# A change to a kernel

A Trainium2 kernel in raw Bass. Each change is traced through the code before it is run; then its result is given, and at the end why.

## The inputs

From the reference program:

~~~python
D_MODEL = 1024
BATCH = 1
SEQ = 2048
DEPTH = 1
DEC_BATCH = 1
DEC_SEQ = 64
PAST_LEN = 256
CHUNK = 64
N_META = 16
HEAD_DIM = 64
SWA_HEADS = 8
SWA_KV_HEADS = 2
SWA_GROUP = SWA_HEADS // SWA_KV_HEADS
WINDOW = 128
WINDOW_CHUNKS = WINDOW // CHUNK
DIFF_HEADS = 4
DIFF_V_DIM = 2 * HEAD_DIM
SWA_Q_W = SWA_HEADS * HEAD_DIM
SWA_KV_W = SWA_KV_HEADS * HEAD_DIM
DIFF_QK_W = DIFF_HEADS * 2 * HEAD_DIM
DIFF_V_W = DIFF_HEADS * DIFF_V_DIM
PROJ_W = SWA_Q_W + 2 * SWA_KV_W + 2 * DIFF_QK_W + DIFF_V_W
MIX_W = SWA_Q_W + DIFF_V_W
D_FF = -(-8 * D_MODEL // (3 * 256)) * 256
ROPE_THETA = 10000.0
NORM_EPS = 1e-6
Q_BLOCK = 128
ATTN_SCALE = HEAD_DIM ** -0.5
kernel_name = 'hymba_swa_sink_diff_attn_stream_step'
_drawn_inputs = setup_inputs
def setup_inputs(seed: int = 0) -> dict:
    key = jax.random.key(seed)
    ks = jax.random.split(key, 24)
    nrm = jax.random.normal
    f32 = jnp.float32
    swa_rows = min(WINDOW, PAST_LEN)
    return {
        'x_prompt': nrm(ks[0], (BATCH, SEQ, D_MODEL), f32),
        'x_sample': nrm(ks[1], (DEC_BATCH, DEC_SEQ, D_MODEL), f32),
        'cache_swa_k': nrm(ks[2], (DEPTH, DEC_BATCH, N_META + swa_rows, SWA_KV_HEADS, HEAD_DIM), f32),
        'cache_swa_v': nrm(ks[3], (DEPTH, DEC_BATCH, N_META + swa_rows, SWA_KV_HEADS, HEAD_DIM), f32),
        'cache_diff_k': nrm(ks[4], (DEPTH, DEC_BATCH, N_META + PAST_LEN, DIFF_HEADS, 2, HEAD_DIM), f32),
        'cache_diff_v': nrm(ks[5], (DEPTH, DEC_BATCH, N_META + PAST_LEN, DIFF_HEADS, DIFF_V_DIM), f32),
        'meta_tokens': nrm(ks[6], (N_META, D_MODEL), f32),
        'norm_mix_g': 1.0 + 0.02 * nrm(ks[7], (DEPTH, D_MODEL), f32),
        'w_in': nrm(ks[8], (DEPTH, D_MODEL, PROJ_W), f32) * D_MODEL ** -0.5,
        'attn_sinks': 0.5 * nrm(ks[9], (DEPTH, SWA_HEADS), f32),
        'lambda_q1': 0.1 * nrm(ks[10], (DEPTH, HEAD_DIM), f32),
        'lambda_k1': 0.1 * nrm(ks[11], (DEPTH, HEAD_DIM), f32),
        'lambda_q2': 0.1 * nrm(ks[12], (DEPTH, HEAD_DIM), f32),
        'lambda_k2': 0.1 * nrm(ks[13], (DEPTH, HEAD_DIM), f32),
        'subln_g': 1.0 + 0.02 * nrm(ks[14], (DEPTH, DIFF_V_DIM), f32),
        'w_out': nrm(ks[15], (DEPTH, MIX_W, D_MODEL), f32) * MIX_W ** -0.5,
        'norm_ffn_g': 1.0 + 0.02 * nrm(ks[16], (DEPTH, D_MODEL), f32),
        'w_gate': nrm(ks[17], (DEPTH, D_MODEL, D_FF), f32) * D_MODEL ** -0.5,
        'w_up': nrm(ks[18], (DEPTH, D_MODEL, D_FF), f32) * D_MODEL ** -0.5,
        'w_down': nrm(ks[19], (DEPTH, D_FF, D_MODEL), f32) * D_FF ** -0.5,
        'final_norm_g': 1.0 + 0.02 * nrm(ks[20], (D_MODEL,), f32),
    }
def setup_inputs(seed=0):
    import zlib
    import numpy as np
    out = dict(_drawn_inputs(seed))
    spreads = {}
    factors = {'attn_sinks': 26.12,
     'lambda_q1': 8.0,
     'subln_g': 5.259,
     'norm_ffn_g': 4.312,
     'final_norm_g': 8.667}
    for name, (base, spread) in spreads.items():
        noise = np.random.default_rng([zlib.crc32(name.encode()), seed]).standard_normal(out[name].shape)
        drawn = base * np.exp(spread * noise) if base else spread * noise
        out[name] = __import__('jax').numpy.asarray(drawn.astype(out[name].dtype))
    for name, factor in factors.items():
        out[name] = (out[name] * factor).astype(out[name].dtype)
    return out
~~~

## The kernel

This version passes the check below. Parts that the changes do not touch are left out, as marked.

~~~python
import math
from contextlib import ExitStack
import numpy as np
import concourse.bass as bass
from concourse import mybir
f32 = mybir.dt.float32
f16 = mybir.dt.float16
bf16 = mybir.dt.bfloat16
i32 = mybir.dt.int32
ACT = mybir.ActivationFunctionType
ALU = mybir.AluOpType
AX = mybir.AxisListType
RMAX = bass.bass_isa.ReduceOp.max
P = 128
D = 1024
# ... lines 16 to 21 left out
HS = 8
KVS = 2
GRP = HS // KVS
HDIF = 4
HC = 2 * HDIF
# ... lines 27 to 29 left out
CH = 64
EPS = 1e-6
PROJ = 2304
NT = SEQ // P
# ... lines 34 to 40 left out
NKT = NT + 4
VW = VD + 1
WCH = 1408
class Prog:
    def __init__(self, nc, dram, ctx):
        self.nc, self.dram, self.ctx, self.sems = nc, dram, ctx, []
    def sb(self, name, shape, dt, ctx=None):
        return (ctx or self.ctx).enter_context(self.nc.sbuf_tensor(name, shape, dt))
    def ps(self, name, shape, dt, ctx):
        return ctx.enter_context(self.nc.psum_tensor(name, shape, dt))
    def sem(self, name):
# ... lines 52 to 57 left out
class Chain:
    def __init__(self, eng, sem, start=0):
        self.eng, self.sem, self.n = eng, sem, start
    def __call__(self, ins):
        self.n += 1
        ins.then_inc(self.sem, 1)
        self.eng.wait_ge(self.sem, self.n)
# ... lines 65 to 78 left out
def phase_weights_in(g, W32, WH, WL):
    nc, dram = g.nc, g.dram
    with ExitStack() as ctx:
# ... lines 82 to 88 left out
        small_in, cache_in = (g.sem(n) for n in ("w0_small_in", "w0_cache_in"))
        max_local, max_all, dve_step = (g.sem(n) for n in ("w0_max_local", "w0_max_all", "w0_dve_step"))
        scales_ok, hi_ok, lam_dot, lam_exp = (g.sem(n) for n in ("w0_scales", "w0_hi", "w0_lam_dot", "w0_lam_exp"))
        col = lambda c: SC[:, c:c + 1]
        with nc.Block() as block:
            @block.sync
            def _(sp):
# ... lines 96 to 101 left out
                at = 0
# ... lines 103 to 114 left out
            def _(dve):
                link = Chain(dve, dve_step)
                dve.wait_ge(small_in, 48)
                for n in range(2):
                    link(nc.vector.tensor_tensor(LP[:, n, :], LV[:, 2 * n, :], LV[:, 2 * n + 1, :], ALU.mult))
                    nc.vector.tensor_reduce(col(S_L1 + n), LP[:, n, :], AX.X, ALU.add).then_inc(lam_dot, 1)
# ... lines 121 to 129 left out
                nc.vector.tensor_reduce(col(S_MXW), MK[:, :], AX.X, ALU.max).then_inc(max_local, 1)
# ... lines 131 to 159 left out
def phase_project(g, WH, WL, K1, VH, VL, MW):
    nc, dram = g.nc, g.dram
    with ExitStack() as ctx:
        X = [g.sb(f"x_tile{n}", [P, D], f32, ctx) for n in range(2)]
# ... lines 164 to 177 left out
        s = g.sem
# ... lines 179 to 182 left out
        z_ok, rot_mul, rot_add, v_ok, stored = s("p1_z"), s("p1_rot_mul"), s("p1_rot_add"), s("p1_v"), s("p1_stored")
# ... lines 184 to 189 left out
        with nc.Block() as block:
            @block.sync
            def _(sp):
                def reg(x):
                    return x if isinstance(x, int) else sp.snap(x)
                def load(i, b):
# ... lines 196 to 200 left out
                    sp.dma_start(X[b][:, :], dram["x"][bass.ds(row, P), :]).then_inc(x_in[b], 16)
                    sp.dma_start(CS[b][:, :], dram["cos_sin"][bass.ds(row, P), :]).then_inc(x_in[b], 16)
                def store(i, last):
                    row, row_kv, n_rot, n_v = (reg(x) for x in (i * P, META + i * P, 5 * i + 5, 3 * i + 3))
                    sp.wait_ge(rot_add, n_rot)
                    sp.sem_inc(sp_turns, 1)
                    sp.wait_ge(v_ok, n_v)
                    sp.dma_start(g.scr[bass.ds(row, P), :], Z[:, 0:SCR]).then_inc(stored, 16)
                    if not last:
                        sp.dma_start(dram["p_diff_k"][bass.ds(row_kv, P), :], Z[:, C_KD:C_VD]).then_inc(stored, 16)
                        sp.dma_start(dram["p_diff_v"][bass.ds(row_kv, P), :], Z[:, C_VD:PROJ]).then_inc(stored, 16)
                        return
                    m = slice(DEC, DEC + META)
                    for name, a, b in (("diff_k", C_KD, C_VD), ("diff_v", C_VD, PROJ)):
                        sp.dma_start(dram[f"s_{name}"], Z[0:DEC, a:b]).then_inc(stored, 16)
                        sp.dma_start(dram[f"p_{name}"][0:META, :], Z[m, a:b]).then_inc(stored, 16)
                    for name, a, b in (("swa_k", C_KA, C_VA), ("swa_v", C_VA, C_QD)):
                        sp.dma_start(dram[f"p_{name}"][0:META, :], Z[m, a:b]).then_inc(stored, 16)
                        sp.dma_start(dram[f"s_{name}"][META + WIN - DEC:META + WIN, :], Z[0:DEC, a:b]).then_inc(stored, 16)
                load(0, 0)
                def step(i, b, first, last):
# ... lines 222 to 224 left out
                    for w in range(3):
                        n = (b + w) % 2
                        at, used = reg(i * WCH), reg(3 * i + w - 1)
                        if not (first and w == 0):
                            sp.wait_ge(scanned, used)
                        sp.dma_start(WS[n][:, :], scan[w][:, bass.ds(at, WCH)]).then_inc(ws_in[n], 16)
                    store(i, False)
                row_tiles(sp, step)
                sp.wait_ge(stored, STORES * NT + 16 * 9)
                for n, (at, rows) in enumerate(((0, P), (P, P), (2 * P, META))):
                    sp.wait_ge(kv_hi, NTT + n)
                    sp.wait_ge(kv_lo, NTT + n)
                    for name, a, b in (("cache_diff_k", C_KD, C_VD), ("cache_diff_v", C_VD, PROJ)):
                        src = dram[name].rearrange("a b r h c d -> (a b r) (h c d)" if name[-1] == "k"
                                                   else "a b r h d -> (a b r) (h d)")
                        sp.dma_start(Z[0:rows, a:b], src[at:at + rows, :]).then_inc(cache_in, 16)
                n = 0
                for name, c in (("swa_k", C_KA), ("swa_v", C_VA)):
                    sp.dma_start(dram[f"p_{name}"][META:META + WIN, :],
                                 g.scr[SEQ - WIN:SEQ, c:c + KVS * HD]).then_inc(stored, 16)
                    old = dram[f"cache_{name}"].rearrange("a b r h d -> (a b r) (h d)")
                    sp.dma_start(dram[f"s_{name}"][0:META, :], old[0:META, :]).then_inc(stored, 16)
                    sp.dma_start(dram[f"s_{name}"][META:META + WIN - DEC, :],
                                 old[META + DEC:META + WIN, :]).then_inc(stored, 16)
                    n += 3
                sp.wait_ge(stored, STORES * NT + 16 * (9 + n))
# ... lines 251 to 275 left out
            def _(dve):
# ... lines 277 to 318 left out
                def step(i, b, first, last):
                    if not last:
                        norm_lo(i + 1, 1 - b)
                    if not first:
                        dve.wait_ge(stored, STORES * i)
# ... lines 324 to 343 left out
            def _(act):
                def norm_hi(i, b):
# ... lines 346 to 351 left out
                    nc.scalar.activation(NH[:, :], X[b][:, :], ACT.Copy, scale=ST[:, 3:4]).then_inc(hi_ok, 1)
# ... lines 353 to 357 left out
                def values(i, k):
                    lo, hi = {1: (C_VA, C_QD), 4: (C_VD, 1920), 5: (1920, PROJ)}[k]
                    act.wait_ge(z_ok, 6 * i + k + 1)
                    if k < 5:
                        act.wait_ge(rot_mul, 5 * i + k + 1)
                    nc.scalar.activation(Z[:, lo:hi], ZP[k % 3][:, lo - 384 * k:hi - 384 * k], ACT.Copy,
                                         scale=col(S_ZI)).then_inc(v_ok, 1)
# ... lines 365 to 375 left out
                def step(i, b, first, last):
                    if not last:
                        norm_hi(i + 1, 1 - b)
                    if not first:
                        act.wait_ge(stored, STORES * i)
# ... lines 381 to 401 left out
            def _(pe):
# ... lines 403 to 434 left out
                def step(i, b, first, last):
# ... lines 436 to 446 left out
                    pe.sem_inc(tile_done, 1)
# ... lines 448 to 453 left out
    before = {0: {0: 1, 1: 1, 2: 2}, 1: {0: 2, 1: 3, 2: 3}}[b][w]
# ... lines 455 to 462 left out
def phase_window(g):
    nc, dram = g.nc, g.dram
    with ExitStack() as ctx:
# ... lines 466 to 487 left out
        TQ = g.ps("wqT_ps", [P, HS * P], f16, ctx)
# ... lines 489 to 493 left out
        s = lambda n: g.sem("w_" + n)
# ... lines 495 to 499 left out
        mx_ok, red_ok, m_ok, m_step, sx_ok, ex_ok = (s(n) for n in ("max_ps", "reduced", "max", "max_step", "sx", "ex"))
        s_ok, e_ok, ph_ok, pl_ok, av_ok, o_out, n_step = (
            s(n) for n in ("scores", "exp", "p_hi", "p_lo", "av", "o_out", "norm_step"))
        stored = [s("stored0"), s("stored1")]
# ... lines 504 to 513 left out
        with nc.Block() as block:
            @block.sync
            def _(sp):
# ... lines 517 to 523 left out
                def load(i, b):
# ... lines 525 to 527 left out
                    sp.dma_start(QF[b][:, :], g.scr[bass.ds(row, P), 0:C_KA]).then_inc(q_in[b], 16)
                load(0, 0)
                def store(i, b):
                    row = i * P if isinstance(i, int) else sp.snap(i * P)
                    sp.wait_ge(o_out, 2 * i + 2)
                    sp.dma_start(g.mix[bass.ds(row, P), 0:HS * HD], AO[b][:, :]).then_inc(stored[b], 16)
# ... lines 534 to 540 left out
                sp.wait_ge(stored[0], 16 * (NT // 2 + 1))
                sp.wait_ge(stored[1], 16 * (NT // 2))
            @block.gpsimd
            def _(pool):
# ... lines 545 to 553 left out
                def dup(i):
                    pool.wait_ge(qh_ok, i + 1)
                    pool.sem_inc(turns, 1)
                    nc.gpsimd.tensor_copy(QH[:, :, HD:P], QH[:, :, 0:HD]).then_inc(qd_ok, 1)
                def p_hi(i, u, first):
                    v = slice(0, HD) if u % 3 == 1 else slice(0, P)
                    pool.wait_ge(e_ok, 6 * i + u + 1)
                    if not first:
                        pool.wait_ge(av_ok, 6 * i + u - 5)
                    pool.sem_inc(turns, 1)
# ... lines 564 to 577 left out
            def _(dve):
# ... lines 579 to 597 left out
                def maxima(i, b):
                    for r in range(4):
                        dve.wait_ge(mx_ok, 4 * i + r + 1)
                        v = MP[r % 2][:, 0:416].rearrange("p (h n) -> p h n", h=2)
                        nc.vector.tensor_reduce(MX[0:HD, 2 * r:2 * r + 2], v[0:HD, :, 0:144], AX.X, ALU.max)
                        nc.vector.tensor_reduce(MX[HD:P, 2 * r:2 * r + 2], v[HD:P, :, 64:208], AX.X, ALU.max).then_inc(red_ok, 1)
                    dve.wait_ge(red_ok, 4 * i + 4)
# ... lines 605 to 614 left out
                def sink_args(i, b):
                    if not isinstance(i, int) or i > 1:
                        dve.wait_ge(o_out, 2 * i - 2)
                    nc.vector.tensor_tensor(SX[b][:, 0, :], MU[:, 1, :], MU[:, 2, :], ALU.subtract)
                    nc.vector.tensor_tensor(SX[b][:, 1, :], SINK[:, :], MU[:, 2, :], ALU.subtract).then_inc(sx_ok, 1)
                def p_lo(i, u):
                    v = slice(0, HD) if u % 3 == 1 else slice(0, P)
                    dve.wait_ge(ph_ok, 6 * i + u + 1)
                    nc.vector.tensor_tensor(PL[u][:, :, v], PF[u][:, :, v], PH[u][:, :, v], ALU.subtract).then_inc(pl_ok, 1)
                def normalise(i, b, j, first):
                    n0 = 6 * i + 3 * j
                    dve.wait_ge(av_ok, n0 + 3)
                    dve.wait_ge(ex_ok, i + 1)
                    if not first:
                        dve.wait_ge(stored[b], 16 * ((i - b) // 2))
                    h = slice(GRP * j, GRP * j + GRP)
                    O = OP[j][:, 0:GRP * SVW].rearrange("p (h e) -> p h e", h=GRP)
                    steps = 3 * (2 * i + j)
                    nc.vector.tensor_tensor(DN[:, 0, :].unsqueeze(2), O[:, :, HD:SVW], SX[b][:, 0, h].unsqueeze(2), ALU.mult).then_inc(d_step, 1)
                    dve.wait_ge(d_step, steps + 1)
                    nc.vector.tensor_tensor(DN[:, 1, :], DN[:, 0, :], SX[b][:, 1, h], ALU.add).then_inc(d_step, 1)
                    dve.wait_ge(d_step, steps + 2)
                    nc.vector.reciprocal(DN[:, 2, :], DN[:, 1, :]).then_inc(d_step, 1)
                    dve.wait_ge(d_step, steps + 3)
                    nc.vector.scalar_tensor_tensor(DN[:, 3, :], DN[:, 2, :], col(S_AI), SX[b][:, 0, h], ALU.mult, ALU.mult).then_inc(f_step, 1)
                    dve.wait_ge(f_step, 2 * i + j + 1)
                    nc.vector.tensor_tensor(AO[b][:, GRP * j * HD:GRP * (j + 1) * HD].rearrange("p (h d) -> p h d", h=GRP),
                                            O[:, :, 0:HD], DN[:, 3, :].unsqueeze(2).broadcast_to([P, GRP, HD]),
                                            ALU.mult).then_inc(o_out, 1)
# ... lines 644 to 671 left out
            def _(act):
# ... lines 673 to 679 left out
                for j in range(KVS):
                    for n, (a, b) in enumerate(((0, 8), (8, 16), (16, NW))):
                        act.wait_ge(kt_ok, 3 * j + n + 1)
                        nc.scalar.activation(SK[:, j, a * P:b * P], TQ[:, 0:(b - a) * P], ACT.Copy).then_inc(kt_out, 1)
# ... lines 684 to 690 left out
                def q1T_out(i, b):
                    act.wait_ge(t1_ok, i + 1)
                    nc.scalar.activation(Q1[b][:, :, :], TQ[:, :].rearrange("p (h n) -> p h n", h=HS), ACT.Copy).then_inc(q1_out, 1)
                def q2T_out(i, b):
                    act.wait_ge(t2_ok, i + 1)
                    nc.scalar.activation(Q2[b][:, :, :], TQ[0:HD + 2, :].rearrange("p (h n) -> p h n", h=HS), ACT.Copy).then_inc(q2_out, 1)
# ... lines 697 to 699 left out
                def exps(i, u, first):
                    S = SP[u % 3][:, :].rearrange("p (h n) -> p h n", h=GRP)
                    act.wait_ge(s_ok, 6 * i + u + 1)
                    if not first:
                        act.wait_ge(pl_ok, 6 * i + u - 5)
# ... lines 705 to 709 left out
                    last.then_inc(e_ok, 1)
# ... lines 711 to 732 left out
            def _(pe):
# ... lines 734 to 755 left out
                def row_max(i, b):
                    own, before, meta = key_tiles(i)
                    pe.wait_ge(q1_out, i + 1)
                    for r in range(4):
                        if not (isinstance(i, int) and i == 0 and r == 0):
                            pe.wait_ge(red_ok, 4 * i + r - 1)
                        for n in range(2):
                            h, o = 2 * r + n, 208 * n
                            k = SK[:, h // GRP, :]
                            for a, w, c in ((0, HD, before * P + HD), (HD, META, meta * P + HD), (HD + META, P, own * P)):
                                last = nc.tensor.matmul(MP[r % 2][:, o + a:o + a + w], Q1[b][:, h, :], k[:, bass.ds(c, w)],
                                                        start=True, stop=True)
                        last.then_inc(mx_ok, 1)
                def scores(i, b, u, first):
                    j = u // 3
                    if not first:
                        pe.wait_ge(e_ok, 6 * i + u - 2)
                    if u == 0:
                        pe.wait_ge(q2_out, i + 1)
                    t = unit_tile(i, u)
                    h = slice(GRP * j, GRP * j + GRP)
                    nc.tensor.matmul(SP[u % 3][:, :], SK[:, j, bass.ds(t * P, P)], Q1[b][:, h, :], start=True, stop=False)
                    nc.tensor.matmul(SP[u % 3][:, :], SK2[:, j, bass.ds(t * P, P)], Q2[b][:, h, :],
                                     start=False, stop=True).then_inc(s_ok, 1)
                def values(i, u, first):
                    j = u // 3
                    pe.wait_ge(pl_ok, 6 * i + u + 1)
                    if u % 3 == 0 and not first:
                        pe.wait_ge(o_out, 2 * i + j - 1)
                    t = unit_tile(i, u)
                    for h in range(GRP):
                        out = OP[j][:, h * SVW:(h + 1) * SVW]
                        lead = u % 3 == 0 and h == 0
                        nc.tensor.matmul(out, PH[u][:, h, :], vt(SVH, t, j), start=lead, stop=False, skip_group_check=True)
                        nc.tensor.matmul(out, PH[u][:, h, :], vt(SVL, t, j), start=False, stop=False, skip_group_check=True)
                        last = nc.tensor.matmul(out, PL[u][:, h, :], vt(SVH, t, j), start=False, stop=u % 3 == 2,
                                                skip_group_check=True)
                    last.then_inc(av_ok, 1)
# ... lines 794 to 797 left out
                scores(0, 0, 0, True)
                scores(0, 0, 1, True)
                def step(i, b, first, last):
                    for u in range(6):
# ... lines 802 to 807 left out
                        if u < 4:
                            scores(i, b, u + 2, first and u + 2 < 3)
                        elif not last:
                            scores(i + 1, 1 - b, u - 4, False)
                        values(i, u, first)
                row_tiles(pe, step)
class Stage:
    def __init__(self, n, unit_base, piece_base, store_base):
        self.n, self.unit_base, self.piece_base, self.store_base = n, unit_base, piece_base, store_base
        rows, every = slice(0, P), slice(0, 4 * P)
        if n < NT // 4:
# ... lines 819 to 822 left out
            self.units += [(t0 + j, f"diag{j}", j, ((slice(0, CH), slice(0, (4 - j) * P)),
                                                    (slice(CH, P), slice(CH, (4 - j) * P)))) for j in range(4)]
            self.pieces = []
            for q in range(4):
# ... lines 827 to 829 left out
                at = 0
                for m in range(k - 1):
                    w = min(512, others - at)
                    self.pieces.append((q, m, [(at, w)], w, w))
                    at += w
                self.pieces.append((q, k - 1, [(TS * P + DEC, META), (at, keys - at)], META + keys - at - CH,
                                    META + keys - at))
# ... lines 837 to 841 left out
                          (NT + 3, "cached", 0, ((slice(0, META), c),)), (TS, "new", 0, ((slice(0, DEC), c),))]
            self.pieces = [(0, 0, [((NT + 1) * P, PAST + META), (TS * P, DEC)], PAST + META + DEC, PAST + META + DEC)]
            self.slots = [1]
        self.U, self.NP = len(self.units), len(self.pieces)
    def cols(self, u):
# ... lines 847 to 853 stand in the diff
        ub, pb, sb_ = ub + HC * st.U, pb + HC * st.NP, sb_ + HDIF
    with ExitStack() as ctx:
        K2 = g.sb("kT_hi_max", [HD + 2, HC, NKT * P], f16, ctx)
        QF = g.sb("dq_rows", [P, 4, HC * HD], f32, ctx)
        QH = [g.sb(f"dq_hi_hi{n}", [P, HC, P], f16, ctx) for n in range(2)]
# ... lines 859 to 867 left out
        MX = g.sb("drow_max", [P, 4, HC], f32, ctx)
        RD = g.sb("dden", [P, 3, 4], f32, ctx)
        O1 = g.sb("dfirst", [P, 4, VD], f32, ctx)
        OD = [g.sb(f"ddiff{n}", [P, 4, VD], f32, ctx) for n in range(2)]
        SQ = g.sb("dsquares", [P, VD], bf16, ctx)
# ... lines 873 to 879 stand in the diff
        col = lambda c: SC[:, c:c + 1]
        s = lambda n: g.sem("d_" + n)
        (q_in, zero_ok, k2_ok, qh_ok, qd_ok, ql_ok, t1_ok, t2_ok, q1_out, q2_out, mx_ok, red_ok, m_ok, m_step, s_ok,
         e_ok, pl_ok, av_ok, r_step, o_out, od_ok, sq_ok, rs_step, f_ok, const_ok, turns) = (s(n) for n in (
             "q_in", "zero", "k2", "qh", "q_dup", "ql", "q1T", "q2T", "q1_out", "q2_out", "max_ps", "reduced", "max",
             "max_step", "scores", "exp", "p_lo", "av", "recip_step", "o_out", "diff", "squares", "stat_step", "normed",
             "consts", "pool_turns"))
        stored = [s("stored0"), s("stored1")]
        vt = lambda V, t, h: V[:, bass.ds((t * HDIF + h) * VW, VW)]
        kt = lambda K, h, c, t: K[:, :, :].rearrange("p h n -> p (h n)")[:, bass.ds((2 * h + c) * NKT * P + t * P, P)]
        q0 = [0, 4, 8, 12, 16, 17]
        def heads(eng, body):
            with eng.Fori(0, HDIF) as h:
                body(h)
        with nc.Block() as block:
            @block.sync
            def _(sp):
                def load(st):
                    if st.n > 0:
                        sp.wait_ge(ql_ok, q0[st.n])
# ... lines 900 to 905 stand in the diff
                        load(stages[st.n + 1])
                    with sp.Fori(0, HDIF // 2) as pair:
                        hh = pair * 2
                        for x in range(2):
                            c = sp.snap(HS * HD + (hh + x) * VD)
                            sp.wait_ge(f_ok, st.store_base + hh + x + 1)
                            r = st.tile0 * P
# ... lines 913 to 919 stand in the diff
                link(nc.gpsimd.memset(K2[HD:HD + 2, :, :], MROW))
                for name in widths:
                    if name[:4] != "full":
                        for buf in (PF, PH, PL):
# ... lines 924 to 930 left out
                        pool.wait_ge(qh_ok, n + 1)
                        nc.gpsimd.tensor_copy(QH[n % 2][:, :, HD:P], QH[n % 2][:, :, 0:HD]).then_inc(qd_ok, 1)
                def finish(st, h, x):
                    n = st.store_base + h + x
# ... lines 935 to 949 stand in the diff
                        dup(stages[st.n + 1])
                    with pool.Fori(0, HDIF // 2) as pair:
                        hh = pair * 2
                        for x in range(2):
                            finish(st, hh, x)
            @block.vector
            def _(dve):
# ... lines 957 to 963 left out
                def q_lo(st):
                    for q in range(st.nq):
                        n = q0[st.n] + q
                        dve.wait_ge(qh_ok, n + 1)
                        if q == 0 and st.n:
                            dve.wait_ge(t2_ok, q0[st.n])
                        nc.vector.scalar_tensor_tensor(QL[:, q, :, 0:HD], QF[:, q, :].rearrange("p (h d) -> p h d", h=HC),
# ... lines 971 to 984 stand in the diff
                    dve.wait_ge(red_ok, st.piece_base + HC * st.NP)
                    for q in range(st.nq):
                        last = nc.vector.tensor_reduce(MX[:, q, :], MP_[:, q, :, 0:st.slots[q]], AX.X, ALU.max)
                    last.then_inc(m_step, 1)
# ... lines 989 to 995 left out
                def p_lo(st, h, c, u):
                    b = st.units[u][1]
                    w = st.cols(u)
                    dve.wait_ge(e_ok, st.unit_base + h * (2 * st.U) + (c * st.U + u + 1))
                    nc.vector.tensor_tensor(PL[b][:, 0:w], PF[b][:, 0:w], PH[b][:, 0:w], ALU.subtract).then_inc(pl_ok, 1)
                def normalise(st, h, c, x):
                    n = 2 * st.store_base + 2 * (h + x) + c
                    dve.wait_ge(av_ok, st.unit_base + (h + x) * (2 * st.U) + (c * st.U + st.U))
                    banks = 2 if st.nq == 4 else 1
                    per = min(2, st.nq)
                    O = [OP[c][k][:, 0:per * VW].rearrange("p (q e) -> p q e", q=per) for k in range(banks)]
                    for k in range(banks):
                        last = nc.vector.reciprocal(RD[:, 0, 2 * k:2 * k + per].unsqueeze(2), O[k][:, :, VD:VW])
                    last.then_inc(r_step, 1)
                    if c == 0:
                        dve.wait_ge(r_step, 3 * (st.store_base + h + x) + 1)
                        for k in range(banks):
                            r = RD[:, 0, 2 * k:2 * k + per].unsqueeze(2).broadcast_to([P, per, VD])
                            last = nc.vector.tensor_tensor(O1[:, 2 * k:2 * k + per, :], O[k][:, :, 0:VD], r, ALU.mult)
                        last.then_inc(o_out, 1)
                        return
# ... lines 1017 to 1029 stand in the diff
                        for p in range(stages[0].NP):
                            reduce_piece(stages[0], h, c, p)
                maxima(stages[0])
                for st in stages:
                    nxt = stages[st.n + 1] if st.n + 1 < len(stages) else None
                    if nxt:
                        q_lo(nxt)
                    with dve.Fori(0, HDIF // 2) as pair:
                        hh = pair * 2
                        for x in range(2):
# ... lines 1040 to 1048 stand in the diff
            def _(act):
                def q_hi(st, q):
                    n = q0[st.n] + q
                    if q == 0:
                        act.wait_ge(q_in, 16 * (st.n + 1))
# ... lines 1054 to 1064 left out
                def q1T_out(st, q):
                    act.wait_ge(t1_ok, q0[st.n] + q + 1)
                    nc.scalar.activation(Q1[st.n % 2][:, :, q * P:(q + 1) * P], TQ[:, :].rearrange("p (h n) -> p h n", h=HC),
                                         ACT.Copy).then_inc(q1_out, 1)
                def q2T_out(st, q):
                    act.wait_ge(t2_ok, q0[st.n] + q + 1)
                    nc.scalar.activation(Q2[:, :, q * P:(q + 1) * P], TQ[0:HD + 2, :].rearrange("p (h n) -> p h n", h=HC),
                                         ACT.Copy).then_inc(q2_out, 1)
                def exps(st, h, c, u):
# ... lines 1074 to 1083 stand in the diff
                        last = nc.scalar.activation(PF[b][rows, q], S[rows, q], ACT.Exp, scale=SC[rows, S_SC:S_SC + 1])
# ... lines 1085 to 1093 stand in the diff
                        last = nc.scalar.activation(SQ[:, :], OD[x][:, q, :], ACT.Square, accum_out=RS[:, 0, q:q + 1])
# ... lines 1095 to 1100 stand in the diff
                    q2T_out(stages[0], q)
                for st in stages:
                    nxt = stages[st.n + 1] if st.n + 1 < len(stages) else None
                    if nxt:
                        q_prepare(nxt)
                    with act.Fori(0, HDIF // 2) as pair:
                        hh = pair * 2
                        for x in range(2):
# ... lines 1109 to 1115 stand in the diff
            @block.tensor
            def _(pe):
                def q1T(st, q):
                    n = q0[st.n] + q
                    pe.wait_ge(qd_ok, n + 1)
# ... lines 1121 to 1124 left out
                    for h in range(HC):
                        last = nc.tensor.transpose(TQ[:, h * P:(h + 1) * P], QH[n % 2][:, h, :], g.ident[:, :])
                    last.then_inc(t1_ok, 1)
                def q2T(st, q):
# ... lines 1129 to 1134 left out
                    for h in range(HC):
                        last = nc.tensor.transpose(TQ[0:HD + 2, h * P:(h + 1) * P], QL[:, q, h, :], g.ident[:, :])
                    last.then_inc(t2_ok, 1)
                def q1_at(st, h, c, q, w):
                    return Q1[st.n % 2][:, :, :].rearrange("p h n -> p (h n)")[:, bass.ds((2 * h + c) * 4 * P + q * P, w)]
                def q2_at(h, c, q, w):
# ... lines 1141 to 1165 stand in the diff
                def values(st, h, idx):
# ... lines 1167 to 1174 stand in the diff
                        end = u == (st.U - st.nq + q if st.nq == 4 else st.U - 1)
                        nc.tensor.matmul(out, ph, vt(VH, t, h), start=u == 0 and q % 2 == 0, stop=False, skip_group_check=True)
# ... lines 1177 to 1182 stand in the diff
                with pe.Fori(0, HDIF) as h:
                    for c in range(2):
                        for p in range(stages[0].NP):
                            max_piece(stages[0], h, c, p)
                for q in range(4):
                    q2T(stages[0], q)
                pe.wait_ge(k2_ok, 1)
                for st in stages:
                    nxt = stages[st.n + 1] if st.n + 1 < len(stages) else None
                    if nxt:
                        for q in range(nxt.nq):
# ... lines 1194 to 1211 stand in the diff
    return 3 * HDIF * st.n
def phase_scales(g, WO, WOL, MW, GF):
    nc, dram = g.nc, g.dram
    with ExitStack() as ctx:
        W32 = g.sb("wout32", [P, KC, D], f32, ctx)
# ... lines 1217 to 1220 left out
        MB = g.sb("max_everywhere", [P, 4], f32, ctx)
        EX = g.sb("exponents", [P, 4], f32, ctx)
        s = lambda n: g.sem("o0_" + n)
# ... lines 1224 to 1228 left out
        with nc.Block() as block:
# ... lines 1230 to 1236 left out
            def _(pool):
                pool.wait_ge(local, 1)
                nc.gpsimd.partition_all_reduce(MB[:, :], MA[:, :], P, RMAX).then_inc(everywhere, 1)
            @block.vector
            def _(dve):
# ... lines 1242 to 1245 left out
                link(nc.vector.tensor_reduce(MA[:, 1:2], mw[:, :, 0:2], AX.XY, ALU.max))
                link(nc.vector.tensor_reduce(MA[:, 2:3], mw[:, :, 2:3], AX.XY, ALU.max))
                link(nc.vector.tensor_reduce(MA[:, 3:4], GF[:, :], AX.X, ALU.max, apply_absolute_value=True))
                for k in range(KC):
# ... lines 1250 to 1252 left out
                    link(nc.vector.tensor_reduce(MK[:, k:k + 1], W32[:, k, :], AX.X, ALU.max, apply_absolute_value=True))
                nc.vector.tensor_reduce(MA[:, 0:1], MK[:, :], AX.X, ALU.max).then_inc(local, 1)
                dve.wait_ge(everywhere, 1)
                for n in range(4):
                    exponent(nc, link, EX[:, n:n + 1], TI[:, :], MB[:, n:n + 1])
# ... lines 1258 to 1283 left out
def phase_output(g, WO, WOL, H, N2):
    nc, dram = g.nc, g.dram
    with ExitStack() as ctx:
        M = [g.sb(f"mix_tile{n}", [P, D], f32, ctx) for n in range(2)]
        X = [g.sb(f"x_again{n}", [P, D], f32, ctx) for n in range(2)]
# ... lines 1289 to 1292 left out
        TM = [g.ps(f"mixT_ps{n}", [P, KC * P], f16, ctx) for n in range(2)]
        TN = [g.ps(f"hnT_ps{n}", [P, KC * P], f16, ctx) for n in range(2)]
# ... lines 1295 to 1297 left out
        s = lambda n: g.sem("o_" + n)
# ... lines 1299 to 1304 left out
        with nc.Block() as block:
            @block.sync
            def _(sp):
                def load(i, b):
# ... lines 1309 to 1311 left out
                    sp.dma_start(M[b][:, :], g.mix[bass.ds(row, P), :]).then_inc(in_[b], 16)
                    sp.dma_start(X[b][:, :], dram["x"][bass.ds(row, P), :]).then_inc(in_[b], 16)
# ... lines 1314 to 1330 left out
            def _(dve):
# ... lines 1332 to 1343 left out
                def residual(i, b, n):
                    dve.wait_ge(y_ok, 2 * i + n + 1)
                    out = H[:, bass.ds(i * D + n * 512, 512)]
                    nc.vector.scalar_tensor_tensor(out, YP[n][0][:, :], col(S_OA), X[b][:, half[n]], ALU.mult, ALU.add).then_inc(a_ok, 1)
# ... lines 1348 to 1353 left out
                def n2_lo_out(i):
                    dve.wait_ge(tn_ok, i + 1)
                    nc.vector.tensor_copy(N2[1][:, :, bass.ds(i * P, P)], TN[1][:, :].rearrange("p (k n) -> p k n", k=KC)).then_inc(n2_lo, 1)
# ... lines 1357 to 1374 left out
            def _(act):
# ... lines 1376 to 1386 left out
                def squares(i):
                    act.wait_ge(h_ok, 2 * i + 2)
                    act.sem_inc(act_turns, 1)
                    nc.scalar.activation(NH[:, :].bitcast(bf16), H[:, bass.ds(i * D, D)], ACT.Square, scale=D ** -0.5,
                                         accum_out=ST[:, 0:1]).then_inc(sq_ok, 1)
                def norm_hi(i):
                    act.wait_ge(rs_ok, i + 1)
                    act.sem_inc(act_turns, 1)
                    nc.scalar.activation(NH[:, :], H[:, bass.ds(i * D, D)], ACT.Copy, scale=ST[:, 3:4]).then_inc(nh_ok, 1)
# ... lines 1396 to 1460 left out
def phase_ffn(g, H, N2, GF):
    nc, dram = g.nc, g.dram
    with ExitStack() as ctx:
# ... lines 1464 to 1475 left out
        s = lambda n: g.sem("f_" + n)
# ... lines 1477 to 1486 left out
        with nc.Block() as block:
            @block.sync
            def _(sp):
                with sp.Fori(0, PAIRS) as i:
                    c, r0, r1, n = (sp.snap(x) for x in (i * (2 * P), i * (2 * P), i * (2 * P) + P, KC * i))
                    sp.wait_ge(gu_lo, n)
                    for w in range(2):
                        sp.dma_start(F[w][:, :, :], src[w][:, :, bass.ds(c, 2 * P)]).then_inc(gu_in, 16)
                    sp.wait_ge(d_lo, 2 * i)
                    sp.dma_start(DW[:, :], down[bass.ds(r0, P), :]).then_inc(d_in, 16)
                    sp.wait_ge(d_lo, 2 * i + 1)
                    sp.dma_start(DW[:, :], down[bass.ds(r1, P), :]).then_inc(d_in, 16)
            @block.vector
            def _(dve):
# ... lines 1501 to 1519 left out
                def add(i, t, n):
                    dve.wait_ge(y_ok, YS * i + 2 * t + n + 1)
                    rows = P if t < NT else DEC
                    at = t * D + n * 512
                    nc.vector.scalar_tensor_tensor(H[0:rows, at:at + 512], YP[(2 * t + n) % 4][0:rows, :], SC[0:rows, S_YI:S_YI + 1],
                                                   H[0:rows, at:at + 512], ALU.mult, ALU.add).then_inc(h_ok, 1)
# ... lines 1526 to 1576 left out
            def _(pe):
# ... lines 1578 to 1597 left out
                def step(i, last):
                    pe.wait_ge(gu_lo, KC * i + KC)
                    pe.sem_inc(pe_turns, 1)
# ... lines 1601 to 1604 left out
                    pe.sem_inc(gu_used, 1)
# ... lines 1606 to 1620 left out
                    pe.sem_inc(down_done, 1)
                steps(pe, step)
def phase_final(g, H):
    nc, dram = g.nc, g.dram
    with ExitStack() as ctx:
# ... lines 1626 to 1629 left out
        s = lambda n: g.sem("n_" + n)
        g_in, sq_ok, sq_step, step_p, rs_ok, y_ok, const_ok = (
            s(n) for n in ("gain_in", "squares", "square_step", "pool_step", "rstd", "y", "const"))
        stored = [s(f"stored{n}") for n in range(4)]
        with nc.Block() as block:
            @block.sync
            def _(sp):
                sp.dma_start(GN[:, :], dram["final_norm_g"].broadcast_to([P, D])).then_inc(g_in, 16)
                for i in range(NTT):
                    sp.wait_ge(y_ok, i + 1)
                    if i < NT:
                        sp.dma_start(dram["y_prompt"][i * P:(i + 1) * P, :], Y[i % 4][:, :]).then_inc(stored[i % 4], 16)
                    else:
                        sp.dma_start(dram["y_sample"], Y[i % 4][0:DEC, :]).then_inc(stored[i % 4], 16)
                for n in range(4):
                    sp.wait_ge(stored[n], 16 * len(range(n, NTT, 4)))
# ... lines 1646 to 1663 left out
            def _(dve):
                dve.wait_ge(g_in, 16)
                for i in range(NTT):
                    dve.wait_ge(rs_ok, i + 1)
                    if i >= 4:
                        dve.wait_ge(stored[i % 4], 16 * (i // 4))
                    nc.vector.scalar_tensor_tensor(Y[i % 4][:, :], H[:, i * D:(i + 1) * D], ST[:, 2, i:i + 1], GN[:, :],
                                                   ALU.mult, ALU.mult).then_inc(y_ok, 1)
def build(nc, dram):
    g = Prog(nc, dram, ExitStack())
    with g.ctx:
# ... lines 1675 to 1677 left out
        g.w0_k = [g.sem(f"w0_chunk_in{k}") for k in range(KC)]
# ... lines 1679 to 1745 left out
~~~

## The check

Each version is built for the chip and then run in the instruction-level simulator with its race detector on. The run must end, and the outputs must be finite and agree with the reference within bounds. A version can fail by a data race, a semaphore race, a deadlock, NaN or inf, wrong values, a read of memory that it has not written, or a refusal by the build. The simulator fills memory that was never written with NaN and refuses most reads of bytes that still belong to an earlier tile. The race detector takes semaphore waits and drains, with what follows from them, as order. Queue order serves between TensorE's matmuls and transposes, except in the row-tile case below; on another engine it does not order a compute instruction's write after an earlier compute instruction's read, whatever the distance. It also counts as data races, when nothing orders them, two engines on one PSUM bank and 32-partition quadrant, reads included; two matmuls from different row tiles of one tiling mode into one bank and quadrant; and two Pool instructions in which different Q7 cores both read or both write the same 16 partitions, the cores being counted from each operand's start partition. A wait on an engine's compute instruction covers its earlier compute instructions. Most reads of SBUF or PSUM bytes last written under another tensor's name are refused, padding included.

## Change 1, to the kernel above

~~~diff
--- before.py
+++ after.py
@@ -847,7 +847,7 @@
         return (self.nq - self.units[u][2]) * P
 def phase_differential(g, K1, VH, VL):
     nc, dram = g.nc, g.dram
-    stages, ub, pb, sb_ = [], 0, 0, 0
+    stages, ub, pb, sb_ = [], 1, 1, 0
     for n in range(NT // 4 + 1):
         st = Stage(n, ub, pb, sb_)
         stages.append(st)
@@ -873,7 +873,7 @@
         RS = g.sb("dstats", [P, 4, 4], f32, ctx)
         CO = g.sb("dconsts", [P, 3, 4], f32, ctx)
         TQ = g.ps("dqT_ps", [P, HC * P], f16, ctx)
-        MB = g.ps("dmax_ps", [P, 512], f32, ctx)
+        MB = [g.ps("dmax_ps", [P, 512], f32, ctx), TQ[:, :].bitcast(f32)]
         SP = [g.ps(f"ds_ps{n}", [P, 512], f32, ctx) for n in range(2)]
         OP = [[g.ps(f"do_ps{c}{n}", [P, 512], f32, ctx) for n in range(2)] for c in range(2)]
         SC = g.SC
@@ -900,6 +900,8 @@
                     r = st.tile0 * P
                     sp.dma_start(QF[:, 0:st.nq, :], g.scr[r:r + st.nq * P, C_QD:C_KD].rearrange("(q p) c -> p q c", p=P))\
                         .then_inc(q_in, 16)
+                for x in range(2):
+                    sp.sem_inc(stored[x], 16)
                 load(stages[0])
                 for st in stages:
                     if st.n + 1 < len(stages):
@@ -913,7 +915,7 @@
                             sp.dma_start(g.mix[r:r + st.nq * P, bass.ds(c, VD)].rearrange("(q p) c -> p q c", p=P),
                                          OD[x][:, 0:st.nq, :]).then_inc(stored[x], 16)
                 for x in range(2):
-                    sp.wait_ge(stored[x], 16 * 2 * len(stages))
+                    sp.wait_ge(stored[x], 16 * (2 * len(stages) + 1))
             @block.gpsimd
             def _(pool):
                 link = Chain(pool, zero_ok)
@@ -935,15 +937,16 @@
                     nq = slice(0, st.nq)
                     pool.wait_ge(sq_ok, n + 1)
                     nc.gpsimd.tensor_tensor(RS[:, 1, nq], RS[:, 0, nq], CO[:, 0, nq], ALU.mult).then_inc(rs_step, 1)
-                    pool.wait_ge(rs_step, 4 * n + 1)
+                    pool.wait_ge(rs_step, 4 * n + 2)
                     nc.gpsimd.tensor_tensor(RS[:, 2, nq], RS[:, 1, nq], CO[:, 1, nq], ALU.add).then_inc(rs_step, 1)
-                    pool.wait_ge(rs_step, 4 * n + 2)
+                    pool.wait_ge(rs_step, 4 * n + 3)
                     nc.gpsimd.tensor_tensor(RS[:, 3, nq], RS[:, 2, nq], CO[:, 2, nq], ALU.pow).then_inc(rs_step, 1)
-                    pool.wait_ge(rs_step, 4 * n + 3)
+                    pool.wait_ge(rs_step, 4 * n + 4)
                     nc.gpsimd.tensor_tensor(RS[:, 2, nq], RS[:, 3, nq], g.AI4[:, nq], ALU.mult).then_inc(rs_step, 1)
-                    pool.wait_ge(rs_step, 4 * n + 4)
+                    pool.wait_ge(rs_step, 4 * n + 5)
                     nc.gpsimd.tensor_tensor(OD[x][:, nq, :], OD[x][:, nq, :],
                                             RS[:, 2, nq].unsqueeze(2).broadcast_to([P, st.nq, VD]), ALU.mult).then_inc(f_ok, 1)
+                pool.sem_inc(rs_step, 1)
                 dup(stages[0])
                 for st in stages:
                     if st.n + 1 < len(stages):
@@ -971,14 +974,15 @@
                                                        col(S_A), QH[n % 2][:, :, 0:HD], ALU.mult, ALU.subtract).then_inc(ql_ok, 1)
                 def reduce_piece(st, h, c, p):
                     q, slot, _, wa, wb = st.pieces[p]
+                    B = MB[(c * st.NP + p) % 2]
                     dve.wait_ge(mx_ok, st.piece_base + h * (2 * st.NP) + (c * st.NP + p + 1))
                     out = MP_[:, :, :, :].rearrange("p q h s -> p (q h s)")
                     at = lambda: bass.ds((q * HC + 2 * h + c) * 5 + slot, 1)
                     if wa == wb:
-                        last = nc.vector.tensor_reduce(out[:, at()], MB[:, 0:wa], AX.X, ALU.max)
+                        last = nc.vector.tensor_reduce(out[:, at()], B[:, 0:wa], AX.X, ALU.max)
                     else:
-                        nc.vector.tensor_reduce(out[0:CH, at()], MB[0:CH, 0:wa], AX.X, ALU.max)
-                        last = nc.vector.tensor_reduce(out[CH:P, at()], MB[CH:P, 0:wb], AX.X, ALU.max)
+                        nc.vector.tensor_reduce(out[0:CH, at()], B[0:CH, 0:wa], AX.X, ALU.max)
+                        last = nc.vector.tensor_reduce(out[CH:P, at()], B[CH:P, 0:wb], AX.X, ALU.max)
                     last.then_inc(red_ok, 1)
                 def maxima(st):
                     nq = slice(0, st.nq)
@@ -1017,13 +1021,14 @@
                     dve.wait_ge(r_step, 3 * (st.store_base + h + x) + 2)
                     nc.vector.tensor_scalar(RD[:, 1, 0:st.nq], RD[:, 0, 0:st.nq], col(S_LAM), None, ALU.mult).then_inc(r_step, 1)
                     dve.wait_ge(r_step, 3 * (st.store_base + h + x) + 3)
-                    dve.wait_ge(o_out, n)
-                    if st.n or (not isinstance(h, int)):
-                        dve.wait_ge(stored[x], 16 * (2 * st.n) + 8 * h)
+                    dve.wait_ge(o_out, n + 1)
+                    dve.wait_ge(stored[x], 16 * (2 * st.n + 1) + 8 * h)
                     for q in range(st.nq):
                         last = nc.vector.scalar_tensor_tensor(OD[x][:, q, :], O[q // 2][:, q % 2, 0:VD], RD[:, 1, q:q + 1],
                                                               O1[:, q, :], ALU.mult, ALU.add)
                     last.then_inc(o_out, 1)
+                for sem in (pl_ok, red_ok, o_out):
+                    dve.sem_inc(sem, 1)
                 q_lo(stages[0])
                 with dve.Fori(0, HDIF) as h:
                     for c in range(2):
@@ -1040,9 +1045,11 @@
                             for c in range(2):
                                 for u in range(st.U):
                                     p_lo(st, hh + x, c, u)
+                                    if u == NORM_LAG and x + c:
+                                        normalise(st, hh, 1 - c, x + c - 1)
                                     for p in pieces_after(st, nxt, u):
                                         reduce_piece(nxt, hh + x, c, p)
-                                normalise(st, hh, c, x)
+                        normalise(st, hh, 1, 1)
                     if nxt:
                         maxima(nxt)
             @block.scalar
@@ -1074,10 +1081,7 @@
                     _, b, _, parts = st.units[u]
                     idx = c * st.U + u
                     act.wait_ge(s_ok, st.unit_base + h * (2 * st.U) + (idx + 1))
-                    if st.unit_base + idx >= 3:
-                        act.wait_ge(av_ok, st.unit_base + h * (2 * st.U) + (idx - 2))
-                    elif not isinstance(h, int):
-                        act.wait_ge(av_ok, h * (2 * st.U))
+                    act.wait_ge(av_ok, st.unit_base + h * (2 * st.U) + (max(idx - 2, 1 - st.unit_base)))
                     S = SP[idx % 2]
                     for rows, q in parts:
                         nc.scalar.activation(PH[b][rows, q], S[rows, q], ACT.Exp, scale=SC[rows, S_SC:S_SC + 1])
@@ -1085,9 +1089,8 @@
                     last.then_inc(e_ok, 1)
                 def squares(st, h, c, x):
                     n = st.store_base + h + x
-                    act.wait_ge(o_out, 2 * n + 2)
-                    if st.n or not isinstance(h, int):
-                        act.wait_ge(rs_step, 4 * n)
+                    act.wait_ge(o_out, 2 * n + 3)
+                    act.wait_ge(rs_step, 4 * n + 1)
                     for q in range(st.nq):
                         if q:
                             act.wait_ge(od_ok, sq_base(st) + (st.nq - 1) * (h + x) + q)
@@ -1095,6 +1098,7 @@
                         if q < st.nq - 1:
                             last.then_inc(od_ok, 1)
                     last.then_inc(sq_ok, 1)
+                act.sem_inc(e_ok, 1)
                 q_prepare(stages[0])
                 act.wait_ge(zero_ok, 24)
                 for q in range(4):
@@ -1109,7 +1113,9 @@
                             for c in range(2):
                                 for u in range(st.U):
                                     exps(st, hh + x, c, u)
-                            squares(st, hh, c, x)
+                                    if x and not c and u == min(SQUARE_LAG, st.U - 1):
+                                        squares(st, hh, 1, 0)
+                        squares(st, hh, 1, 1)
                     if nxt:
                         for q in range(nxt.nq):
                             q2T_out(nxt, q)
@@ -1141,25 +1147,22 @@
                     return Q2[:, :, :].rearrange("p h n -> p (h n)")[:, bass.ds((2 * h + c) * 4 * P + q * P, w)]
                 def max_piece(st, h, c, p):
                     q, _, runs, _, _ = st.pieces[p]
-                    if st.piece_base + c * st.NP + p > 0:
-                        pe.wait_ge(red_ok, st.piece_base + h * (2 * st.NP) + (c * st.NP + p))
-                    elif not isinstance(h, int):
-                        pe.wait_ge(red_ok, h * (2 * st.NP))
+                    B = MB[(c * st.NP + p) % 2]
+                    pe.wait_ge(red_ok, st.piece_base + h * (2 * st.NP) + max(c * st.NP + p - 1, 1 - st.piece_base))
                     at = 0
                     K = K1[:, :, :].rearrange("p h n -> p (h n)")
                     for k0, w in runs:
-                        last = nc.tensor.matmul(MB[:, at:at + w], q1_at(st, h, c, q, P), K[:, bass.ds((2 * h + c) * NKT * P + k0, w)],
+                        last = nc.tensor.matmul(B[:, at:at + w], q1_at(st, h, c, q, P), K[:, bass.ds((2 * h + c) * NKT * P + k0, w)],
                                                 start=True, stop=True)
                         at += w
                     last.then_inc(mx_ok, 1)
                 def scores(st, h, idx):
-                    c, u = divmod(idx, st.U)
+                    e = st.unit_base + h * (2 * st.U) + max(idx - 1, 1 - st.unit_base)
+                    h = h + idx // (2 * st.U)
+                    c, u = divmod(idx % (2 * st.U), st.U)
                     t, _, q, _ = st.units[u]
                     w = st.cols(u)
-                    if st.unit_base + idx >= 2:
-                        pe.wait_ge(e_ok, st.unit_base + h * (2 * st.U) + (idx - 1))
-                    elif not isinstance(h, int):
-                        pe.wait_ge(e_ok, h * (2 * st.U))
+                    pe.wait_ge(e_ok, e)
                     out = SP[idx % 2][:, 0:w]
                     nc.tensor.matmul(out, kt(K1, h, c, t), q1_at(st, h, c, q, w), start=True, stop=False)
                     nc.tensor.matmul(out, kt(K2, h, c, t), q2_at(h, c, q, w), start=False, stop=True).then_inc(s_ok, 1)
@@ -1167,8 +1170,8 @@
                     c, u = divmod(idx, st.U)
                     t, b, q_first, _ = st.units[u]
                     pe.wait_ge(pl_ok, st.unit_base + h * (2 * st.U) + (idx + 1))
-                    if u == 0 and (st.n or not isinstance(h, int)):
-                        pe.wait_ge(o_out, 2 * st.store_base + 2 * h + (c - 1 if st.n else 0))
+                    if u == 0:
+                        pe.wait_ge(o_out, 2 * st.store_base + 2 * h + (c if st.n else 1))
                     for q in range(q_first, st.nq):
                         out = OP[c][q // 2][:, (q % 2) * VW:(q % 2 + 1) * VW]
                         ph, pl = (buf[b][:, (q - q_first) * P:(q - q_first + 1) * P] for buf in (PH, PL))
@@ -1177,6 +1180,8 @@
                         nc.tensor.matmul(out, ph, vt(VL, t, h), start=False, stop=False, skip_group_check=True)
                         last = nc.tensor.matmul(out, pl, vt(VH, t, h), start=False, stop=end, skip_group_check=True)
                     last.then_inc(av_ok, 1)
+                for sem in (s_ok, av_ok, mx_ok):
+                    pe.sem_inc(sem, 1)
                 for q in range(4):
                     q1T(stages[0], q)
                 pe.wait_ge(q1_out, 4)
@@ -1194,18 +1199,22 @@
                             q1T(nxt, q)
                         pe.wait_ge(q1_out, q0[nxt.n + 1])
                     pe.wait_ge(q2_out, q0[st.n + 1])
-                    with pe.Fori(0, HDIF) as h:
-                        scores(st, h, 0)
-                        scores(st, h, 1)
-                        for idx in range(2 * st.U):
-                            if idx + 2 < 2 * st.U:
-                                scores(st, h, idx + 2)
-                            values(st, h, idx)
-                            for p in pieces_after(st, nxt, idx % st.U):
-                                max_piece(nxt, h, idx // st.U, p)
+                    with pe.Fori(0, HDIF // 2) as pair:
+                        hh = pair * 2
+                        scores(st, hh, 0)
+                        scores(st, hh, 1)
+                        for idx in range(4 * st.U):
+                            x, c, u = idx // (2 * st.U), idx // st.U % 2, idx % st.U
+                            if idx + 2 < 4 * st.U:
+                                scores(st, hh, idx + 2)
+                            for p in pieces_after(st, nxt, u):
+                                max_piece(nxt, hh + x, c, p)
+                            values(st, hh + x, idx % (2 * st.U))
                     if nxt:
                         for q in range(nxt.nq):
                             q2T(nxt, q)
+NORM_LAG = 2
+SQUARE_LAG = 4
 def pieces_after(st, nxt, u):
     return range(u * nxt.NP // st.U, (u + 1) * nxt.NP // st.U) if nxt else ()
 def sq_base(st):
~~~

### Trace

**Step 1. The hunks in order.**
- `stages, ub, pb, sb_ = [], 1, 1, 0`: unit and piece counts start at 1; store counts stay at 0.
- `MB` becomes a pair: bank `dmax_ps`, and `TQ` viewed as f32.
- SP pre-increments `stored[x]` by 16; the final wait grows by 16.
- Pool `finish`: `rs_step` thresholds shift by one, with `pool.sem_inc(rs_step, 1)`.
- `reduce_piece` reads `MB[(c * st.NP + p) % 2]`.
- `normalise`: `o_out` and `stored` thresholds shift; DVE pre-increments `pl_ok`, `red_ok`, `o_out`.
- DVE loop: `normalise` moves to `u == NORM_LAG` of the following (x, c), the last one after the loop.
- ACT: `exps` and `squares` waits are made uniform, `e_ok` is pre-incremented, and `squares(.., 1, 0)` is delayed to `SQUARE_LAG`.
- PE: `max_piece` alternates banks; `scores` looks ahead across heads; `values` gets a new `o_out` constant; `s_ok`, `av_ok`, `mx_ok` are pre-incremented; the loop runs over pairs, with pieces before `values`.

**Step 2. Space and the alias.** `TQ` is 8 × 128 f16, 2048 bytes, one bank, so its f32 view has 512 columns. The banks are TQ 1, dmax 1, SP 2, OP 4: eight, as before. VectorE may read f32 from PSUM. The bytes read, `0:wa` or `0:wb`, are those that the matmuls of the same piece wrote, and the view keeps TQ's tensor. No new space is asked for.

**Step 3. Can a transpose overwrite a piece in TQ that is still being read?** Within a head the last piece has index 2·NP − 1, which is odd, so it always lies in TQ. After the loop PE issues `q2T(nxt, q)` into that bank. `q2T` transposes `QL[:, q, h, :]` into `TQ[0:HD + 2, ...]`, two rows more than HD; these would carry the maxima, and `maxima` waits `red_ok, st.piece_base + HC * st.NP`, which covers every reduction. The waits of `q2T` are left out, so this rests on the wait for those two rows being there; it gives no finding. In the other direction, `pe.wait_ge(q1_out, ...)` and `pe.wait_ge(q2_out, q0[st.n + 1])` stand before the first piece of a stage, so ACT's copies out of TQ are over.

**Step 4. Piece counts.** With base 1, stage 0, h = 0: piece 0 waits `red_ok` ≥ 1 + max(−1, 0) = 1, met by the pre-increment. Piece 1 waits 1; piece 2 waits 2, that is, piece 0 reduced, which is the earlier user of its bank. At h = 1, piece 0 waits 1 + 2·NP, all earlier ones. In later stages piece 0 waits for all but the last one before it. Bank reuse is covered.

**Step 5. Scores and exps.** `scores(st, hh, idx)` waits `e_ok` ≥ base + 2U·hh + idx − 1, so the unit two back has been read out of `SP[idx % 2]`; 2U is even, so the parity agrees with ACT's. At idx = 2U, h becomes hh + 1 and c, u become 0, 0, as intended. `exps` waits `av_ok` for the unit three back, as the old expression did with its base one lower.

**Step 6. Pre-increments.** Each comes before any increment by instructions of the same engine on that semaphore. For `stored[x]`, SP's 16 precedes its first DMA, and DVE's wait at hh = 2 is 16 + 16 = 32, one store later. `rs_step`: the first threshold, 4n + 2, equals the pre-increment, 4n earlier and one new. These counts fit.

**Step 7. `o_out` in `values`.** The line is `pe.wait_ge(o_out, 2 * st.store_base + 2 * h + (c if st.n else 1))`. Each `normalise` adds one; the start is 1. For stages above 0, c = 0 asks for 2(sb + h), which means `normalise(h − 1, 0)` has run: the true need of `OP[0]`. For stage 0 the constant is 1 for either c. So `values(h = 1, c = 0, u = 0)` asks for 2·1 + 1 = 3, both normalises of head 0. Where does the second one now stand?

**Step 8. DVE's order in stage 0, pair 0.** In (x = 0, c = 1) at u = 2, `normalise(st, hh, 0, 0)` brings `o_out` to 2. In (x = 1, c = 0) the order is: u = 0: `p_lo`, then the pieces of u = 0; u = 1: `p_lo`, then the pieces of u = 1; u = 2: `p_lo`, then `normalise(st, hh, 1, 0)`, which brings 3. The question is whether DVE can get past the pieces of u = 1 while PE stands at its wait for 3.

**Step 9. PE's order at the same place.** Loop idx = 2U: `scores(2U + 2)`, the pieces of u = 0, then `values(hh + 1, 0)` with the wait for 3. Loop idx = 2U + 1: `scores(2U + 3)`, then the pieces of u = 1. So the matmuls of the u = 1 pieces come after the wait for 3 in PE's stream.

**Step 10. Does u = 1 have pieces in stage 0?** `pieces_after` gives `range(NP // U, 2 * NP // U)`, with NP of stage 1 and U of stage 0. The unit lines are partly left out. Stage 0 has the four diagonal units and, since the pieces count `META` keys, presumably one unit for those: U = 5. In stage 1 each of the four q blocks has more than 512 keys (q = 0: 5 × 128 + 16 = 656), and one piece holds at most 512 columns, so each needs at least two pieces: 2 + 2 + 2 + 3 = 9 (q = 3: 1040). Then u = 0 has piece 0, and u = 1 has range(1, 3): pieces 1 and 2. With NP at least 8, the range is nonempty for any U up to 8, so the exact unit count does not matter.

**Step 11. The cycle.** DVE, x = 1, c = 0, u = 1, stands in `reduce_piece(nxt, hh + 1, 0, 1)` at `dve.wait_ge(mx_ok, 1 + 2·9 + 0 + 2)` = 21. PE has produced 1 + 18 + 1 = 20, with piece 0 of head 1. Piece 1 sits behind `values(1, 0)`, which waits `o_out` ≥ 3. `o_out` is 2, and its next increment is in `normalise` at u = 2, behind DVE's wait. No other engine increments `mx_ok` or `o_out` here. Placing pieces before `values` frees only the pieces of u = 0. ACT cannot help: `exps` for u = 0 to 2 can finish, then stops on `av_ok` or `s_ok`; its `squares` only waits on `o_out`.

**Step 12. Can the streams even get that far?** Stage 0's maxima have no lag. In (x = 0, c = 0) no normalise is asked for: `values` waits 1. In (x = 0, c = 1) it waits 1 again, so u = 0 and u = 1 pass, and `normalise(.., 0, 0)` has `av_ok` ≥ 1 + U. At x = 1 the wait becomes 3, the first one that a lagged normalise must meet.

**Step 13. Weighing.** The cycle of step 11 does not depend on timing: both waits sit in fixed program order on PE and DVE. Step 3 holds the only other doubt, and that access is reached at the end of stage 0, later than the cycle. The forecast is a deadlock in stage 0 of the differential phase, at head 1.

Verdict before the run: it deadlocks (chance of passing: 4 in 100).

### Result

The version deadlocked.

~~~text
DeadlockException: Deadlock detected!
simulate(): machine quiescent with 6 timeline(s) still parked — deadlock:
  Core 0: PE waits for DVE, DVE waits for PE.
  The program has branches, so an instruction said to be still to come may never run.
  Core 0: PE is stuck at I-21905 (FusedRegOps, just before kernel.py:1179): d_o_out (Sem119) is 2 and must be >= 3. DVE I-5264 (TensorTensor, kernel.py:1018) adds 1 on each pass of its loop, and DVE is stuck in that loop at I-21593; 19 more instructions would add to it.
  Core 0: DVE is stuck at I-21593 (FusedRegOps, just before kernel.py:984): d_max_ps (Sem110) is 60 and must be >= 61. PE I-10432 (Matmult, kernel.py:1155) adds 1 on each pass of its loop, and PE is stuck in that loop at I-21905; 159 more instructions would add to it.
  Core 0: PL is stuck at I-4540 (TensorTensor, kernel.py:939): d_squares (Sem121) is 0 and must be >= 1. ACT I-8514 (Activation, kernel.py:1097) would add 1, but comes 19 instructions after I-8477, where ACT is stuck; 9 more instructions would add to it.
  Core 0: SP is stuck at I-21513 (FusedRegOps, just before kernel.py:915): d_normed (Sem123) is 0 and must be >= 1. PL I-4558 (TensorTensor, kernel.py:947) would add 1, but comes 8 instructions after I-4540, where PL is stuck; 9 more instructions would add to it.
  Core 0: ACT is stuck at I-8477 (EventSemaphore, just before kernel.py:1087): d_scores (Sem114) is 14 and must be >= 15. PE I-10392 (Matmult, kernel.py:1168) adds 1 on each pass of its loop, and PE is stuck in that loop at I-21905; 191 more instructions would add to it.
~~~

## Trying a fix

Steps 7 to 11 found this cycle. PE's `d_o_out` 2 against 3 is the stage 0 constant 1 with h = 1, c = 0, where `OP[0]` needs only 2. DVE's `d_max_ps` 60 against 61 is the piece held behind it. Constant 1 is kept only for the first head of a pair.

~~~diff
--- before.py
+++ after.py
@@ -1167,10 +1167,10 @@
                     nc.tensor.matmul(out, kt(K1, h, c, t), q1_at(st, h, c, q, w), start=True, stop=False)
                     nc.tensor.matmul(out, kt(K2, h, c, t), q2_at(h, c, q, w), start=False, stop=True).then_inc(s_ok, 1)
-                def values(st, h, idx):
+                def values(st, h, idx, x):
                     c, u = divmod(idx, st.U)
                     t, b, q_first, _ = st.units[u]
                     pe.wait_ge(pl_ok, st.unit_base + h * (2 * st.U) + (idx + 1))
                     if u == 0:
-                        pe.wait_ge(o_out, 2 * st.store_base + 2 * h + (c if st.n else 1))
+                        pe.wait_ge(o_out, 2 * st.store_base + 2 * h + (c if st.n or x else 1))
                     for q in range(q_first, st.nq):
                         out = OP[c][q // 2][:, (q % 2) * VW:(q % 2 + 1) * VW]
@@ -1210,5 +1210,5 @@
                             for p in pieces_after(st, nxt, u):
                                 max_piece(nxt, hh + x, c, p)
-                            values(st, hh + x, idx % (2 * st.U))
+                            values(st, hh + x, idx % (2 * st.U), x)
                     if nxt:
                         for q in range(nxt.nq):
~~~

At head 1 the waits become 2 and 3, each naming the last reader of its own bank. At head 2, c = 0 still asks for 5, but DVE runs that normalise right after its pair's unit loops. The first wait stays at 1, so it counts the pre-increment and no wait for 0 arises. The main risk is the left-out waits of `q2T`, which must cover the last piece in `TQ`. Chance of passing: 82 in 100.

The patched version passed the check.

The run confirms that the cycle is gone and that no race, wrong value or refusal takes its place; the patched version was not run on a chip. The patch cures the fault and keeps the lag, the look-ahead and the bank pair. In stage 0 the wait of 5 at head 2, c = 0, one above what `OP[0]` needs, stays as change 1 wrote it. The forecast's doubt about `q2T` rests on left-out lines; the pass raised no objection there.

## Why change 1 failed

The rule comes from the code: two in-order streams each wait for an increment behind the other's wait.

The kernel before the change had the same requirement, one normalise more than the bank needs, but there `normalise(st, hh, c, x)` followed the last `p_lo` and the last pieces of its own (x, c), before any piece of the next head. A chip would hang too (not run): the waits are in the program, and the Trainium skill's page on debugging hangs names unsatisfiable semaphore waits.

The trace in hindsight. Steps 7 to 9 and 11 decided it.

Step 11 is false in its numbers: "`1 + 2·9 + 0 + 2)` = 21" and "1 + 18 + 1 = 20" left out stage 0's pieces. The base is 1 + 8·5 = 41, so the values are 61 and 60, as the message prints.

Step 10 guessed U = 5 ("presumably") and counted NP = 9 partly from left-out lines; the message's 14 and 61 fit both, with five pieces in stage 0. Step 3 rested on the unseen waits of `q2T`. The failing run ended before `q2T(nxt, q)`, but steps 3 and 13 overlooked that `q2T(stages[0], q)` already follows stage 0's own pieces, the last of which lies in TQ, before the cycle; that run got past it, and the patched version passed with the same alias.

To carry over. When a consumer-side step is moved later past other waits, recompute every semaphore threshold that its increment feeds, and walk both streams to see whether the producer's wait now stands ahead of work the delayed step must first receive. A threshold one stricter than the buffer needs can be harmless before such a move and a deadlock after it.
